# A change to a kernel

A Trainium2 kernel in raw Bass. Each change is traced through the code before it is run; then its result is given, and at the end why.

## The inputs

From the reference program:

~~~python
D_MODEL = 2048
BATCH = 1
SEQ = 256
DEPTH = 2
HEAD_DIM = 128
MIX_WIDTH = 2048
Q_BLOCK = 128
ROPE_THETA = 10000.0
EPS = 1e-6
MASKED = -1e30
FORCED = 1e9
NSA_HEADS = 8
NSA_KV_GROUPS = 2
NSA_CMP_LEN = 32
NSA_CMP_STRIDE = 16
NSA_CMP_HIDDEN = 256
NSA_SEL_LEN = 64
NSA_SEL_TOPN = 16
NSA_WINDOW = 512
DIFF_HEADS = 4
DIFF_QK_DIM = 64
DIFF_V_DIM = 128
DSA_HEADS = 12
DSA_KV_HEADS = 4
IDX_HEADS = 16
IDX_DIM = 64
DSA_TOPK_MAX = 256
MEM_HEADS = 4
MEM_LEN = 256
EVEN_SPLITS = (
    NSA_HEADS * HEAD_DIM,
    6 * NSA_KV_GROUPS * HEAD_DIM,
    NSA_HEADS * 3,
    NSA_HEADS * HEAD_DIM,
    DIFF_HEADS * 2 * DIFF_QK_DIM,
    DIFF_HEADS * 2 * DIFF_QK_DIM,
    DIFF_HEADS * DIFF_V_DIM,
    DIFF_HEADS * DIFF_V_DIM,
    MEM_HEADS * HEAD_DIM,
    MEM_HEADS * HEAD_DIM,
)
EVEN_IN = sum(EVEN_SPLITS)
ODD_IN = sum(ODD_SPLITS)
DEPTH_2 = 1
POOL_WIDTH = 1024
POOL_WINDOWS = (2, 4, 8, 16)
POOL_GROUPS = len(POOL_WINDOWS)
POOL_GROUP = POOL_WIDTH // POOL_GROUPS
def setup_inputs(seed=0):
    out = dict(first_inputs(seed))
    for name, value in second_inputs(seed + 1).items():
        if name != "x":
            out[name + "_2"] = value
    return out
def setup_inputs(seed=0):
    import zlib
    import numpy as np
    out = dict(_drawn_inputs(seed))
    spreads = {}
    factors = {'norm_gain': 3.049,
     'mem_norm_gain': 8.0,
     'mem_qk_gain': 8.0,
     'nsa_qk_gain': 8.0,
     'diff_qk_gain': 5.539,
     'diff_lambda': 7.103,
     'diff_subln_gain': 6.381,
     'dsa_qk_gain': 8.0,
     'g_mix_2': 4.806,
     'g_cross_2': 8.0,
     'g_mem_2': 8.0,
     'g_ffn_2': 64.0,
     'g_final_2': 7.839}
    for name, (base, spread) in spreads.items():
        noise = np.random.default_rng([zlib.crc32(name.encode()), seed]).standard_normal(out[name].shape)
        drawn = base * np.exp(spread * noise) if base else spread * noise
        out[name] = __import__('jax').numpy.asarray(drawn.astype(out[name].dtype))
    for name, factor in factors.items():
        out[name] = (out[name] * factor).astype(out[name].dtype)
    return out
~~~

## The kernel

This version passes the check below. Parts that the changes do not touch are left out, as marked.

~~~python
import math
from contextlib import ExitStack
import concourse.bass as bass
from concourse import mybir
import numpy as np
F32 = mybir.dt.float32
F32R = mybir.dt.float32r
BF16 = mybir.dt.bfloat16
I32 = mybir.dt.int32
U32 = mybir.dt.uint32
ALU = mybir.AluOpType
ACT = mybir.ActivationFunctionType
AX = mybir.AxisListType.X
P = 128
D = 2048
S = 256
NT = S // P
KC = D // P
DH = 128
# ... lines 20 to 22 left out
RAW = 4
COLS = 512
STEP_GZ, STEP_CI = 352, 368
N_CMP, CMP_STRIDE, CMP_LEN, CMP_HID = 15, 16, 32, 256
E1 = 128
EA_KV, EA_G, EA_Z, EB, EM, EVEN_IN = 1024, 2560, 2584, 3608, 5656, 6680
# ... lines 29 to 70 left out
        self.src, self.shape = src, shape
# ... lines 72 to 75 left out
def build_in(nc, A, out, ctx):
# ... lines 77 to 98 left out
    def W(off, *shape):
        n = int(np.prod(shape))
        assert off + n <= WORK, (off, shape)
        v = work[:, off:off + n]
        if len(shape) == 2:
            v = v.rearrange("p (a b) -> p a b", a=shape[0])
        elif len(shape) == 3:
            v = v.rearrange("p (a b c) -> p a b c", a=shape[0], b=shape[1])
        return v
# ... lines 108 to 111 left out
    evac_act = sem("evac_act")
    evac_dve = sem("evac_dve")
# ... lines 114 to 118 left out
    both = sem("both")
# ... lines 120 to 124 left out
    dve_step = sem("dve_step")
# ... lines 126 to 144 left out
    late_in = sem("late_in")
# ... lines 146 to 187 left out
    class Gemm:
        def __init__(self, w, c0, c1, dst, step=COLS, order=(0, 1, 2, 3)):
            self.step, self.order = step, order
            self.first = len(items) // 4
            self.dst = dst
            self.widths = []
            self.act0, self.dve0 = evacs[-1]
            self.adds = dst is None
            for c in range(c0, c1, step):
                n = min(step, c1 - c)
                self.widths.append(n)
                evacs.append((evacs[-1][0] + (not self.adds), evacs[-1][1] + 1))
                for j in order if c == c0 else range(4):
                    at = 4 * KC // 4 * P * c + j * P * 4 * n
                    items.append(Item(w[at:at + P * 4 * n].rearrange("(p x) -> p x", p=P), (4, n)))
    class OutGemm:
        def __init__(self, w, parts, columns):
            self.first, self.parts = len(items) // 4, parts
            self.act0, self.dve0 = evacs[-1]
            self.steps = [[(j, c, j == part[0], j == part[-1]) for c in cols for j in part]
                          for part, cols in zip(parts, columns)]
            for j, c, _, _ in self.steps[0] + self.steps[1]:
                at = 4 * KC // 4 * P * COLS * c + j * P * 4 * COLS
                items.append(Item(w[at:at + P * 4 * COLS].rearrange("(p x) -> p x", p=P), (4, COLS)))
            evacs.append((evacs[-1][0], evacs[-1][1] + 8))
        def part(self, p):
            return 4 * self.first + p * len(self.steps[0]), 4 * p, self.steps[p]
# ... lines 215 to 221 left out
    BQT, BKT = W(8192, 8, S), W(10240, 4, S)
    A_PROJ = W(11520, NT, 3608)
    AQT, AKT = W(4096, 8, S), W(6144, 4, S)
    RAWT, WINDOWS = W(10240, 4, S), Y[:, :, 0:1024]
# ... lines 226 to 231 stand in the diff
    IQT, IKZ = W(14496, 8, S), W(16544, 2, S)
    def part(name, k):
        return A[f"{name}.{k}"]
    g_memkv = [None, None]
# ... lines 236 to 240 left out
    g_akv = Gemm(part("even_w", EA_KV), 0, EA_G - EA_KV, A_PROJ[:, :, EA_KV:EA_G])
    g_b = Gemm(part("even_w", EB), 0, EM - EB, B_PROJ)
    g_aq = Gemm(part("even_w", 0), 0, EA_KV, A_PROJ[:, :, 0:EA_KV])
# ... lines 244 to 249 left out
    g_gz = Gemm(part("even_w", EA_G), 0, EB - EA_G, A_PROJ[:, :, EA_G:EB], STEP_GZ)
# ... lines 251 to 279 left out
    QTR = 32
# ... lines 281 to 291 left out
    class Turn:
        def __init__(self, blocks, split=False, dve_only=False):
            self.first, self.blocks, self.split = len(turn_counts) - 1, blocks, split
            for b, (_, outs) in enumerate(blocks):
# ... lines 296 to 303 left out
    def head_turn(srcs, dst, scale=None):
# ... lines 305 to 310 left out
    def row_turn(src, gain, quarters=(0, 1, 2, 3), shift=0):
# ... lines 312 to 329 left out
    def heads_of(t, c0, n, dh=DH):
        return [t[:, :, c0 + h * dh:c0 + (h + 1) * dh] for h in range(n)]
    def plain_units(n_heads, qT, kT, vs, dst, mask=None, causal_keys=False, kind="plain", gate=None):
        us = []
        for t in range(NT):
            for h in range(0, n_heads, 2):
                us.append(dict(tile=t, nk=(t + 1) if causal_keys else NT, kind=kind,
# ... lines 337 to 339 left out
                               dst=dst(t, h), gate=None if gate is None else gate(t, h)))
        return us
    G_MEM, G_X0, G_X1, G_MIX, G_MEM2, G_CROSS, G_FFN = range(7)
    plan = {}
# ... lines 344 to 375 left out
    KCN = W(22352, 2, P)
# ... lines 377 to 380 left out
    ROPE_C = W(23952, 256)
# ... lines 382 to 475 left out
    gsm = sb("gsm", [P, 4, P])
# ... lines 477 to 483 left out
    def _(sp):
# ... lines 485 to 487 left out
        for n in range(n_static):
# ... lines 489 to 495 left out
            dst = raw[:, n % RAW, 0:it.size]
            sp.dma_start(dst, it.src).then_inc(landed[n % RAW], 16)
# ... lines 498 to 502 left out
        for n, (what, q) in enumerate(order):
            base, src = n_static + QTR * n, uu if what == "U" else vv
            if (what, q) == ("V", HALVED):
                for k in range(2):
                    with sp.Fori(0, HLOOPS) as i:
                        for s in range(RAW):
                            sp.wait_ge(lo_done, 4 * i + (base + 16 * k + s - RAW + 1))
# ... lines 510 to 513 left out
            with sp.Fori(0, QTR // RAW) as i:
                for s in range(RAW):
                    sp.wait_ge(lo_done, 4 * i + (base + s - RAW + 1))
                    sp.dma_start(raw[:, s], src[bass.ds(4 * i + (q * QTR + s), 1)].rearrange("a p c -> p (a c)")
                                 ).then_inc(landed[s], 16)
        for t in range(NT):
            sp.wait_ge(dve_out, t + 1)
            sp.dma_start(out[0, t * P:(t + 1) * P, 1024:2048], x[:, t, 1024:2048]).then_inc(out_done, 16)
    AT_MK_ROOTS, AT_MK_HEADS, AT_MK_TURN = 2, 3, 5
# ... lines 523 to 530 stand in the diff
    AT_ROPE, AT_TURN, AT_SCORES, AT_SQUARES, AT_C_KEYS, AT_ROOTS, AT_HEADS = 13, 17, 21, 26, 30, 36, 37
    class Steps:
        def __init__(self, eng, s):
            self.eng, self.s, self.n, self.phase = eng, s, 0, 0
            self.sq = 0
# ... lines 536 to 549 left out
        def begin(self, g):
            self.slot, self.base = -1, g if isinstance(g, int) else 4 * g.first
        def until(self, slot):
            while self.slot < slot:
                yield
        def meet_at(self, slot):
            self.arrive()
            yield from self.until(slot)
            self.wait_all()
        def pair_at(self, slot):
            self.pairs += 1
            self.eng.drain().then_inc(both, 1)
            yield from self.until(slot)
            self.eng.wait_ge(both, 2 * self.pairs)
        def pair(self):
            self.pairs += 1
            self.eng.drain().then_inc(both, 1)
            self.eng.wait_ge(both, 2 * self.pairs)
        def hand(self):
            self.eng.drain().then_inc(handed, 1)
        def take(self):
            self.hands += 1
            self.eng.wait_ge(handed, self.hands)
        def side(self, program, n):
            if program is not None:
                self.slot = n - self.base
                next(program, None)
        def rest(self, program):
            self.slot = 10 ** 6
            for _ in program:
                pass
    @block.tensor
    def _(pe):
        st = Steps(pe, None)
        turns = {}
        def turn_pair(name):
            if name not in turns:
                turns[name] = [turn_steps(plan[name]), 0]
            steps, pair = turns[name]
            if name == "mem0":
                pe.wait_ge(mem_half, 32)
                if pair >= 2:
# ... lines 592 to 600 left out
            if name in ("x1", "x2"):
                pe.wait_ge(evac_dve, g_out[name == "x2"].dve0 + 4 + pair + 1)
            if name == "x3":
                pe.wait_ge(evac_dve, g_out2.dve0 + 8)
            next(steps)
            turns[name][1] += 1
        def gemm(g, side=None, turned=None, turning=None):
# ... lines 608 to 632 left out
            def emptied(i):
                if not isinstance(i, int) or g.dve0 + i - 1 > 0:
                    if not g.adds:
                        pe.wait_ge(evac_act, i + (g.act0 - 1))
                    pe.wait_ge(evac_dve, i + (g.dve0 - 1))
# ... lines 638 to 653 left out
        def out_part(g, p, rows=None, ahead=0, turning=None, side=None):
            first, sum0, steps = g.part(p)
# ... lines 656 to 658 left out
            for m, (j, c, begins, ends) in enumerate(steps):
                n = first + m
                if begins:
                    pe.wait_ge(evac_act, g.act0 - (n_sum == 0))
                    pe.wait_ge(evac_dve, g.dve0 + n_sum - 1)
# ... lines 664 to 686 left out
        def turn_steps(T):
            for b, (srcs, outs) in enumerate(T.blocks):
                n = T.first + b
                if n >= 4:
                    a, d = turn_counts[n - 3]
                    if a:
                        pe.wait_ge(turn_act, a)
                    if d:
                        pe.wait_ge(turn_dve, d)
                for i, s in enumerate(srcs):
                    rows, w = s.shape[0], s.shape[-1]
                    mm = pe.transpose(ps[0:w, 4 + n % 4, i * P:i * P + rows], s, ident[0:rows, 0:rows])
                mm.then_inc(turn_ready, 1)
                if b % 2 == 1:
                    yield
# ... lines 702 to 769 left out
        def cross_side():
            yield
            pe.wait_ge(evac_act, g_xk.act0 + 1)
            pe.wait_ge(evac_dve, g_xk.dve0 + 1)
            yield from turn_steps(plan["xk"])
        def memory_side(l):
            yield from st.until(AT_MEM_TURN + 1)
            st.take()
# ... lines 778 to 783 left out
        def qk_phases():
            for _ in range(3):
                st.meet()
        def cmp_gemm(side):
            for j in range(2):
                pe.wait_ge(evac_act, cmp_act0 - 1 + j)
                pe.wait_ge(evac_dve, cmp_dve0 - 1 + j)
# ... lines 791 to 805 left out
        def first_side():
            yield from memory_side(0)
            yield from st.until(AT_RAW)
            pe.wait_ge(evac_act, g_akv.act0 + 1)
            pe.wait_ge(evac_dve, g_akv.dve0 + 1)
# ... lines 811 to 813 left out
            st.take()
# ... lines 815 to 819 left out
            yield from st.until(AT_CH)
            attended(plan["ab"])
            pe.wait_ge(evac_act, cmp_act0 + 2)
            yield from turn_steps(plan["cht"])
            turned(plan["cht"])
            for j in range(2):
                for g in range(2):
                    for c in range(2):
                        mm = pe.matmul(ps[0:N_CMP, 7, (2 * j + g) * P:(2 * j + g + 1) * P],
                                       CHT[:, j, c, g * 16:g * 16 + N_CMP], W2[:, j, c], start=(c == 0), stop=(c == 1),
                                       skip_group_check=True)
            mm.then_inc(cmp_ready, 1)
            yield from st.until(AT_ROWS)
            st.take()
            yield from st.until(AT_KCT)
# ... lines 835 to 841 stand in the diff
            if r == 0:
                for t in range(NT):
                    for h in range(8):
                        mm = pe.matmul(ps[:, 2, t * P + h * 16:t * P + h * 16 + N_CMP], AQT[:, h, t * P:(t + 1) * P],
                                       KCT[:, h // 4, 0:N_CMP], start=(t + h == 0), stop=True, skip_group_check=True)
# ... lines 847 to 885 left out
        def index_side():
            yield from memory_side(1)
            yield from st.until(AT_TURN + 1)
            st.take()
# ... lines 890 to 905 left out
        for _ in range(3):
# ... lines 907 to 923 left out
        pe.wait_ge(evac_dve, g_out[0].dve0 + 4)
        for r, _ in enumerate(attend_steps(plan["as"])):
# ... lines 926 to 958 left out
        out_part(g_out2, 1, rows="y2", ahead=2, turning=("mem2", (3, 5, 6)))
# ... lines 960 to 972 left out
        for j in range(4):
            n = 4 * co_first + j
            pe.wait_ge(lo_done, n + 1)
            for t in range(NT):
                o = ps[:, 2 * (j % 2) + t, :]
                if j >= 2 and t == 0:
                    pe.wait_ge(evac_dve, co_dve0 + j - 1)
# ... lines 980 to 990 left out
        pe.wait_ge(evac_dve, co_dve0 + 4)
        scaled_pair(0)
        scaled_pair(1)
        def key_scores(g):
            if g == 0:
                turned(plan["sk"])
            pe.wait_ge(evac_act, pq_act0 + g + 1)
            pe.wait_ge(evac_dve, pq_dve0 + g + 1)
# ... lines 999 to 1007 left out
        for g in range(4):
            if g >= 2:
                pe.wait_ge(evac_act, pq_act0 + g - 1)
                pe.wait_ge(evac_dve, pq_dve0 + g - 1)
# ... lines 1012 to 1146 left out
    SS, RR, NEG, RSUM, RINV, LAMC, M8 = 0, 64, 132, 140, 148, 156, 168
    ANG_R, ANG_CS = W(18528, NT, 2, 16), W(19648 + 32, NT, 2, 16)
    def sm(a, n=1):
        return small[:, a:a + n]
    def hv(ap, h):
        return ap.rearrange("p (h d) -> p h d", h=h)
    def head_jobs(t, c0, n, dh, g, scale=1.0, rope=True, step=None):
        step = step or n
        return [(t[:, tile, c0 + h * dh:c0 + (h + step) * dh], step, dh, g, scale, rope, tile)
                for h in range(0, n, step) for tile in range(NT)]
    SCALE = DH ** -0.5
    J_mk = head_jobs(MKV, 0, 4, DH, 1, 1.0, False) + head_jobs(MKV1, 0, 4, DH, 2, 1.0, False)
    J_mq = head_jobs(M_PROJ, 0, 4, DH, 3, SCALE, False)
# ... lines 1160 to 1166 stand in the diff
    ROPE64 = W(23440, NT, 128)
    ROPE_IN = W(14496, NT, 256)
    ROPE64_IN = W(21632, NT, 128)
    @block.scalar
    def _(act):
        st = Steps(act, act_step)
# ... lines 1173 to 1175 left out
        def load(dst, src):
            act.dma_start(dst, src).then_inc(late_in, 16)
            late[0] += 16
        def loaded():
            act.wait_ge(late_in, late[0])
# ... lines 1181 to 1198 left out
        def turn_pair(name):
            if name not in turns:
                turns[name] = turn_steps(plan[name])
            next(turns[name])
        def gemm(g, side=None, turned=None, turning=None, rows=None):
            def evac(i):
# ... lines 1205 to 1208 left out
                dst = g.dst[1 + i][:, 0, 0:w] if isinstance(g.dst, tuple) else g.dst[:, 0, i * g.step:i * g.step + w]
                act.wait_ge(norm_r, norms[0])
                act.activation(dst, ps[:, 2 * par, 0:w], ACT.Copy, scale=sm(NR)).then_inc(evac_act, 1)
            for i in range(len(g.widths)):
                for j in range(4):
# ... lines 1214 to 1216 left out
                    if rows is not None:
# ... lines 1218 to 1225 left out
        def out_part(g, p, rows=None, fore=0, turning=None, side=None):
            first, sum0, steps = g.part(p)
            for _ in range(fore):
# ... lines 1229 to 1239 left out
        def norm_part(rows, slot, short):
# ... lines 1241 to 1244 left out
            if slot == (2 if short else 4):
                act.wait_ge(norm_var, norms[0])
                act.activation(sm(NSD, 2), sm(NSUM, 2), ACT.Sqrt).then_inc(norm_sd, 1)
# ... lines 1248 to 1250 left out
        def turn_steps(T):
            for b, (srcs, outs) in enumerate(T.blocks):
                n = T.first + b
                if T.split:
                    act.wait_ge(turn_ready, n + 1)
                    for hi, lo, (c0, c1), gain in outs:
                        act.activation(hi, ps[:, 4 + n % 4, c0:c1], ACT.Copy,
                                       scale=1.0 if gain is None else gain).then_inc(turn_act, 1)
                elif n % 2 == 0:
                    act.wait_ge(turn_ready, n + 1)
                    for dst, (r0, r1), (c0, c1), scale in outs:
                        src = ps[r0:r1, 4 + n % 4, c0:c1]
                        if len(dst.shape) == 3:
                            src = src.rearrange("p (a b) -> p a b", a=dst.shape[1])
                        act.activation(dst, src, ACT.Copy, scale=scale or 1.0).then_inc(turn_act, 1)
                if b % 2 == 1:
                    yield
# ... lines 1268 to 1296 left out
        def squares(jobs, sq=SQ):
            for j, (src, n, dh, *_, where) in enumerate(jobs):
                if sqs[0]:
                    act.wait_ge(sq_free, sqs[0])
                rows = src.shape[0]
                dst = W(sq, n * dh)[0:rows]
                if len(src.shape) == 3:
                    dst = hv(dst, n)
                act.activation(dst, src, ACT.Square).then_inc(sq_ready, 1)
                sqs[0] += 1
                if j % 2 == 1:
                    yield
        def qk(jobs, tables=(), mid=None, end=None):
# ... lines 1310 to 1315 left out
            tot = sum(j[1] for j in jobs)
# ... lines 1317 to 1329 left out
        def keys_side():
            act.wait_ge(evac_dve, g_memkv[1].dve0 + 2)
# ... lines 1332 to 1334 left out
            tot = sum(j[1] for j in J_mk)
# ... lines 1336 to 1344 left out
        def memory_side(l):
            loaded()
            act.wait_ge(evac_dve, g_m[l].dve0 + 2)
            yield from squares(J_mq)
            yield from st.pair_at(AT_MEM_ROOTS)
            tot = sum(j[1] for j in J_mq)
            act.activation(sm(SS, tot), sm(SS, tot), ACT.Sqrt)
            if l == 0:
# ... lines 1353 to 1358 left out
                load(ROPE_A, A["rope128"])
                load(PET, A["pe_t"])
                load(W2, A["cmp_w2"])
                load(ROPE_C, A["rope_cmp"])
# ... lines 1363 to 1365 left out
            loaded()
# ... lines 1367 to 1377 left out
        def first_side():
# ... lines 1379 to 1382 left out
            loaded()
            yield from st.until(AT_K - 1)
            yield from st.pair_at(AT_K)
            act.wait_ge(evac_dve, g_akv.dve0 + 3)
            yield from squares(J_ak)
            yield from st.until(AT_K_ROOTS - 1)
            yield from st.pair_at(AT_K_ROOTS)
            tot = sum(j[1] for j in J_ak)
            act.activation(sm(SS, tot), sm(SS, tot), ACT.Sqrt)
            yield from st.pair_at(AT_K_HEADS)
            yield from st.until(AT_B_SQUARES)
            act.wait_ge(evac_dve, g_b.dve0 + 2)
            yield from squares(J_b)
            yield from st.until(AT_B_ROOTS - 1)
            yield from st.pair_at(AT_B_ROOTS)
            tot = sum(j[1] for j in J_b)
            act.activation(sm(SS, tot), sm(SS, tot), ACT.Sqrt)
# ... lines 1400 to 1408 left out
            yield from turn_steps(plan["bq"])
            yield from turn_steps(plan["bk"])
            yield from st.until(AT_B)
            steps = attend_steps(plan["ab"])
# ... lines 1413 to 1422 stand in the diff
            yield from turn_steps(plan["cht"])
            yield from st.until(AT_SUB - 1)
            yield from st.pair_at(AT_SUB)
            yield from squares(J_sub)
            yield from st.until(AT_SUB_ROOTS - 1)
            yield from st.pair_at(AT_SUB_ROOTS)
            tot = sum(j[1] for j in J_sub)
            act.activation(sm(SS, tot), sm(SS, tot), ACT.Sqrt)
            silu(B_PROJ[:, :, 1536:2048])
# ... lines 1432 to 1442 stand in the diff
                                  ).then_inc(vbd_in, 16)
# ... lines 1444 to 1456 stand in the diff
                act.activation(PC, PC, ACT.Exp).then_inc(comp_exp, 1)
            if r == 6:
                act.wait_ge(comp_mm, 2)
                act.activation(PCT, ps[:, 3, 0:2 * P].rearrange("p (t k) -> p t k", t=NT), ACT.Copy
# ... lines 1461 to 1468 left out
        def pool_side():
            yield from st.until(AT_ANGLES - 1)
            loaded()
# ... lines 1472 to 1482 left out
            loaded()
# ... lines 1484 to 1486 left out
        def index_side():
            yield from memory_side(1)
            yield from st.until(AT_ROPE - 1)
            loaded()
# ... lines 1491 to 1497 left out
            for v in range(16):
# ... lines 1499 to 1502 left out
                if v % 2 == 1 and st.slot == AT_SQUARES - 1:
                    yield from st.pair_at(AT_SQUARES)
                    act.wait_ge(evac_act, g_c.act0 + 3)
                    act.wait_ge(evac_dve, g_c.dve0 + 3)
                    sums = squares(J_c, SQ_C)
                elif v % 2 == 1:
                    if st.slot in (AT_SQUARES, AT_SQUARES + 1):
                        next(sums)
                    yield
            yield from st.until(AT_C_KEYS)
            load(ROPE_IN, A["rope128"])
            act.wait_ge(evac_act, g_c.act0 + 4)
            act.wait_ge(evac_dve, g_c.dve0 + 4)
            yield from sums
            loaded()
            yield from st.until(AT_ROOTS - 1)
            yield from st.pair_at(AT_ROOTS)
            tot = sum(j[1] for j in J_c)
# ... lines 1521 to 1523 left out
            act.wait_ge(evac_dve, g_cz.dve0 + 3)
# ... lines 1525 to 1551 left out
        def hidden(j):
            act.wait_ge(item_used, 4 * cmp_first + 4 * j + 4)
            act.activation(CH[0:32, j], ps[0:32, 2 * ((cmp_first + j) % 2), 0:CMP_HID], ACT.Silu).then_inc(evac_act, 1)
# ... lines 1555 to 1565 left out
        for r, _ in enumerate(attend_steps(plan["as"])):
# ... lines 1567 to 1608 left out
        out_part(g_out2, 1, rows="y2", fore=2, turning=("mem2", (3, 5, 6)))
# ... lines 1610 to 1625 left out
        def squared(j):
            act.wait_ge(evac_dve, co_dve0 + j + 1)
# ... lines 1628 to 1638 left out
        act.activation(sm(NSD, 2), sm(NSUM, 2), ACT.Sqrt).then_inc(norm_sd, 1)
# ... lines 1640 to 1649 left out
        def pq_evac(g):
            act.wait_ge(item_used, 4 * (pq_first + g) + 4)
            act.activation(PQT[:, 4 * g:4 * g + 2], ps[:, 2 * (g % 2), :].rearrange("p (a t) -> p a t", a=2),
                           ACT.Copy).then_inc(evac_act, 1)
# ... lines 1654 to 1757 left out
        for t in range(NT):
# ... lines 1759 to 1763 left out
            act.activation(sm(138 + t), sm(136 + t), ACT.Sqrt).then_inc(fin_sd, 1)
# ... lines 1765 to 1772 left out
    def _(pool):
# ... lines 1774 to 1780 left out
    def _(dve):
        st = Steps(dve, dve_step)
# ... lines 1783 to 1807 left out
        def gemm(g, side=None, turned=None, turning=None, normed=False):
            def evac(i):
# ... lines 1810 to 1815 left out
                else:
                    dst = g.dst[1 + i][:, 1, 0:w] if isinstance(g.dst, tuple) else g.dst[:, 1, i * g.step:i * g.step + w]
                    e = dve.tensor_scalar(dst, ps[:, 2 * par + 1, 0:w], sm(NR + 1), None, ALU.mult)
                e.then_inc(evac_dve, 1)
# ... lines 1820 to 1833 left out
        def out_part(g, p, rows=None, fore=0, turning=None, side=None):
            first, sum0, steps = g.part(p)
            n_sum = sum0
            def evac(m):
# ... lines 1838 to 1841 left out
                e.then_inc(evac_dve, 1)
# ... lines 1843 to 1868 left out
        def turn_steps(T):
            for b, (srcs, outs) in enumerate(T.blocks):
                n = T.first + b
                if T.split:
                    for m, (hi, lo, (c0, c1), gain) in enumerate(outs):
                        dve.wait_ge(turn_act, turn_counts[n + 1][0])
                        src = ps[:, 4 + n % 4, c0:c1]
                        if gain is None:
                            dve.tensor_tensor(lo, src, hi.bitcast(F32), ALU.subtract).then_inc(turn_dve, 1)
                        else:
                            dve.scalar_tensor_tensor(out=lo, in0=src, scalar=gain, in1=hi.bitcast(F32),
                                                     op0=ALU.mult, op1=ALU.subtract).then_inc(turn_dve, 1)
                elif n % 2 == 1:
                    dve.wait_ge(turn_ready, n + 1)
                    for dst, (r0, r1), (c0, c1), scale in outs:
                        src = ps[r0:r1, 4 + n % 4, c0:c1]
                        if len(dst.shape) == 3:
                            src = src.rearrange("p (a b) -> p a b", a=dst.shape[1])
                        if scale:
                            dve.tensor_scalar(dst, src, scale, None, ALU.mult).then_inc(turn_dve, 1)
                        else:
                            dve.tensor_copy(dst, src).then_inc(turn_dve, 1)
                if b % 2 == 1:
                    yield
        def attend(T):
            for _ in attend_steps(T):
                pass
        def attend_steps(T):
            N = len(T.units)
            lag = 2 if T.aside and not T.rework else 3
            for r in range(N + lag):
                if r < N:
# ... lines 1901 to 1903 left out
                    dve.tensor_reduce(sm(NEG + 2 * (n % 4), 2), hv(ps[:, units[n]["bank"], 0:2 * w], 2), AX, ALU.max,
                                      negate=True).then_inc(m_ready, 1)
                if 1 <= r <= N:
# ... lines 1907 to 1910 left out
                    if u["kind"] == "dilated":
                        pb = PB[:, n % 2, :, 0:w]
                        done(dve.tensor_tensor(pb, pb, COUNT[:, u["tile"], 0:w].unsqueeze(1).broadcast_to([P, 2, w]),
# ... lines 1914 to 1929 left out
                if r >= lag:
# ... lines 1931 to 1935 left out
                    o = hv(ps[:, 7 if T.aside else n % 2, 0:nv * P], nv)
                    if u["kind"] == "gated" and not u["sets"]:
                        for i in range(2):
                            y = u["dst"][:, i * P:(i + 1) * P]
                            e = dve.scalar_tensor_tensor(out=y, in0=o[:, i], scalar=sm(RINV + c + i), in1=y,
                                                         op0=ALU.mult, op1=ALU.add)
                    elif u["kind"] == "diff":
                        e = dve.tensor_copy(u["dst"], o[:, 0])
                    else:
                        e = dve.tensor_tensor(hv(u["dst"], 2), o,
                                              sm(RINV + c, 2).unsqueeze(2).broadcast_to([P, 2, P]), ALU.mult)
                    e.then_inc(o_used, 1)
                yield
            dve.wait_ge(o_used, T.first + N)
# ... lines 1950 to 1964 stand in the diff
            dve.tensor_tensor(nb[:, :, half:dh], na[:, :, 0:half], b(Sn[:, half:dh], half), ALU.mult)
            if n * dh > 512:
                yield
            done(dve.tensor_tensor(nc_, na, b(C, dh), ALU.mult))
            done(dve.tensor_tensor(dst, nc_, nb, ALU.add))
# ... lines 1970 to 1976 stand in the diff
                sqs[0] += 1
                dve.wait_ge(sq_ready, sqs[0])
                rows = src.shape[0]
                dve.tensor_reduce(small[0:rows, SS + off:SS + off + n], hv(W(sq, n * dh)[0:rows], n), AX,
# ... lines 1981 to 1986 left out
            for (src, n, dh, *_), o in zip(jobs, offs):
                rows = src.shape[0]
                v = small[0:rows, SS + o:SS + o + n]
                dve.tensor_scalar(v, v, 1.0 / dh, EPS, ALU.mult, ALU.add)
            if at:
                yield from st.until(at[0] - 1)
                yield from st.pair_at(at[0])
                if mid:
                    mid()
                yield from st.pair_at(at[1])
            else:
                st.meet()
                if mid:
                    mid()
                st.meet()
            done(dve.reciprocal(sm(RR + off0, off - off0), sm(SS + off0, off - off0)))
            table_of = None
            for k, ((src, n, dh, g, scale, rope, where), o) in enumerate(zip(jobs, offs)):
                rows = src.shape[0]
                r = small[0:rows, RR + o:RR + o + n]
                src = src if len(src.shape) == 3 else hv(src, n)
# ... lines 2008 to 2018 stand in the diff
                        dve.tensor_tensor(tab[:, :, 0:dh], base[:, :, 0:dh], bb(gb), ALU.mult)
                        dve.tensor_tensor(tab[:, :, dh:dh + half], base[:, :, dh:dh + half], bb(gb[:, half:dh]),
                                          ALU.mult)
                        done(dve.tensor_tensor(tab[:, :, dh + half:2 * dh], base[:, :, dh + half:2 * dh],
                                               bb(gb[:, 0:half]), ALU.mult))
# ... lines 2024 to 2033 stand in the diff
                    done(dve.tensor_tensor(src, na, gsm[:, g, 0:dh].unsqueeze(1).broadcast_to([rows, n, dh]),
                                           ALU.mult))
                    if jobs is J_sub and k == len(J_sub) - 1:
                        gate_by(Y[:, :, 1024:1536], B_PROJ[:, :, 1536:2048])
            if not at:
# ... lines 2039 to 2041 left out
        def keys_side():
            yield from qk_steps(J_mk, None, None, at=(AT_MK_ROOTS, AT_MK_HEADS))
            yield from st.until(AT_MK_TURN - 1)
            yield from st.pair_at(AT_MK_TURN)
            st.hand()
# ... lines 2047 to 2052 left out
        def memory_side(l):
            yield from qk_steps(J_mq, None, None, at=(AT_MEM_ROOTS, AT_MEM_HEADS))
            yield from st.until(AT_MEM_TURN - 1)
            yield from st.pair_at(AT_MEM_TURN)
            st.hand()
# ... lines 2058 to 2062 left out
        def windows(j):
            t4 = WINDOWS[:, j].rearrange("p (l g c) -> p l g c", l=CMP_LEN, g=2)
            src = RAWT[:, 2 * j:2 * j + 2]
            for g in range(2):
                w = src[:, g].rearrange("p (c l) -> p l c", l=CMP_STRIDE)
                for h in range(2):
                    e = dve.tensor_tensor(t4[:, 16 * h:16 * h + 16, g, 0:N_CMP], w[:, :, h:h + N_CMP],
                                          PET[:, j, 16 * h:16 * h + 16].unsqueeze(2).broadcast_to([P, 16, N_CMP]),
# ... lines 2071 to 2081 left out
        def first_side():
# ... lines 2083 to 2095 left out
            yield from qk_steps(J_ak, None, ROPE_A, at=(AT_K_ROOTS, AT_K_HEADS))
# ... lines 2097 to 2100 left out
            yield from qk_steps(J_b, lambdas, None, at=(AT_B_ROOTS, AT_B_HEADS))
            yield from st.until(AT_B_TURN - 1)
            yield from st.pair_at(AT_B_TURN)
            st.hand()
# ... lines 2105 to 2109 left out
            yield from turn_steps(plan["bq"])
            yield from turn_steps(plan["bk"])
            yield from st.until(AT_B)
            steps = attend_steps(plan["ab"])
# ... lines 2114 to 2125 stand in the diff
            yield from st.pair_at(AT_SUB)
            heads = qk_steps(J_sub, None, None, at=(AT_SUB_ROOTS, AT_SUB_HEADS))
            while st.slot < AT_KCN:
                next(heads)
                yield
            next(heads)
# ... lines 2132 to 2134 left out
            for g in range(2):
                dve.tensor_copy(KCN[0:N_CMP, g], ps[0:N_CMP, 7, g * P:(g + 1) * P])
                dve.tensor_copy(VCR[0:N_CMP, g], ps[0:N_CMP, 7, (2 + g) * P:(3 + g) * P])
            st.hand()
            yield from heads
# ... lines 2140 to 2159 stand in the diff
        VB, MX = W(24752, NT, 16), W(24784, NT, 8)
        def bh8(ap):
            return ap.unsqueeze(1).broadcast_to([P, 8, N_CMP])
        def compressed(r):
            if r == 1:
                done(dve.tensor_scalar(VB, VIS, -1.0, -MASKED, ALU.add, ALU.mult))
                dve.wait_ge(comp_mm, 1)
                for t in range(NT):
                    pc = PC[:, t].rearrange("p (h c) -> p h c", h=8)[:, :, 0:N_CMP]
                    sc = ps[:, 2, t * P:(t + 1) * P].rearrange("p (h c) -> p h c", h=8)[:, :, 0:N_CMP]
                    done(dve.tensor_tensor(pc, sc, bh8(VIS[:, t, 0:N_CMP]), ALU.mult))
                    done(dve.tensor_tensor(pc, pc, bh8(VB[:, t, 0:N_CMP]), ALU.add))
                    done(dve.tensor_reduce(MX[:, t], pc, AX, ALU.max))
                    e = dve.tensor_tensor(pc, pc, MX[:, t].unsqueeze(2).broadcast_to([P, 8, N_CMP]), ALU.subtract)
                e.then_inc(comp_soft, 1)
            if r == 3:
                dve.wait_ge(comp_exp, 1)
                for t in range(NT):
                    pc = PC[:, t].rearrange("p (h c) -> p h c", h=8)
                    done(dve.tensor_tensor(pc, pc, VIS[:, t].unsqueeze(1).broadcast_to([P, 8, 16]), ALU.mult))
# ... lines 2180 to 2182 left out
                    e = dve.tensor_tensor(pc, pc, MX[:, t].unsqueeze(2).broadcast_to([P, 8, 16]), ALU.mult)
# ... lines 2184 to 2201 left out
        def rotate_part(c0):
            for t in range(NT):
                v = hv(D_PROJ[:, t, c0:c0 + 1024], 8)
                cs = ANG_CS[:, t, 0].unsqueeze(1).broadcast_to([P, 8, 16])
                sn = ANG_CS[:, t, 1].unsqueeze(1).broadcast_to([P, 8, 16])
                x1, x2 = v[:, :, 0:16], v[:, :, 16:32]
                r = [hv(W(18624 + 128 * i, 128), 8) for i in range(4)]
# ... lines 2209 to 2254 left out
        def index_side():
# ... lines 2256 to 2258 left out
            for t in range(NT):
                for h in range(2):
                    v = hv(C_PROJ[:, t, 2560 + 512 * h:3072 + 512 * h], 8)
                    rotate(v, v, 8, 64, ROPE64_IN[:, t, 0:64], ROPE64_IN[:, t, 64:128])
                    rotate(C_PROJ[:, t, 3584:3648].unsqueeze(1), IK2[:, t, 64 * h:64 * h + 64].unsqueeze(1), 1, 64,
# ... lines 2264 to 2272 left out
            st.hand()
# ... lines 2274 to 2278 left out
            for v in range(16):
# ... lines 2280 to 2285 left out
                        in1=causal[:, t] if b + i == 0 else accs[t], op0=ALU.mult, op1=ALU.add)
                    if i == 0:
                        done(e)
                e.then_inc(rel_used, 1)
# ... lines 2290 to 2296 stand in the diff
                    yield
            a, o = accs, [W(SCR + 1536, S), W(SCR, S)]
            best = [sm(M8, 8), sm(M8 + 8, 8)]
            for r in range(8):
# ... lines 2301 to 2307 left out
                if st.slot == AT_C_KEYS:
                    next(heads)
# ... lines 2310 to 2314 left out
            yield from heads
# ... lines 2316 to 2335 left out
        gemm(g_aq, side)
# ... lines 2337 to 2342 left out
        st.pair()
        for r, _ in enumerate(attend_steps(plan["as"])):
            compressed(r)
        gate_by(Y[:, :, 0:1024], A_PROJ[:, :, 2584:3608])
        st.pair()
        st.hand()
# ... lines 2349 to 2380 left out
        out_part(g_out2, 1, rows="y2", fore=2, turning=("mem2", (3, 5, 6)))
# ... lines 2382 to 2394 left out
        for j in range(4):
# ... lines 2396 to 2400 left out
            e.then_inc(evac_dve, 1)
# ... lines 2402 to 2417 left out
        def pq_evac(g):
            dve.wait_ge(item_used, 4 * (pq_first + g) + 4)
            dve.tensor_copy(PQT[:, 4 * g + 2:4 * g + 4], ps[:, 2 * (g % 2) + 1, :].rearrange("p (a t) -> p a t", a=2)
                            ).then_inc(evac_dve, 1)
# ... lines 2422 to 2507 left out
        for _ in choosing:
# ... lines 2509 to 2542 left out
        def weave(q, g):
            def step(i, s, last=False):
# ... lines 2545 to 2669 left out
    rows = [a.pop("mem_norm_gain")[None], a.pop("norm_gain")] + [
        a.pop(k) for k in ("g_mix_2", "g_mem_2", "g_cross_2", "g_ffn_2")]
# ... lines 2672 to 2678 left out
    def cut(w, step=COLS):
        rows, width = w.shape
# ... lines 2681 to 2690 left out
    for c0, c1, step in ((EM, EVEN_IN, COLS), (EB, EM, COLS), (EA_KV, EA_G, COLS), (0, EA_KV, COLS), (EA_G, EB, STEP_GZ)):
        a[f"even_w.{c0}"] = cut(w[:, c0:c1], step)
    w = a.pop("odd_w_in")[0]
    for c0, c1, step in ((OM, ODD_IN, COLS), (OI, OZ, STEP_CI), (0, OI, COLS), (OZ, OM, COLS)):
# ... lines 2695 to 2712 left out
~~~

## The check

Each version is built for the chip and then run in the instruction-level simulator with its race detector on. The run must end, and the outputs must be finite and agree with the reference within bounds. A version can fail by a data race, a semaphore race, a deadlock, NaN or inf, wrong values, a read of memory that it has not written, or a refusal by the build. The simulator fills memory that was never written with NaN and refuses most reads of bytes that still belong to an earlier tile.

## Change 1, to the kernel above

~~~diff
--- before.py
+++ after.py
@@ -226,6 +226,7 @@
     SCR = 18736
     SQ, TA, TB_ = SCR, SCR + 768, SCR + 1536
     TAB = SCR + 2304
+    AQ_SCRATCH = (4096, 4608, 6144, 6656)
     C_PROJ = W(4096, NT, 5200)
     SQ_C = 4096 + 3664
     CQT = W(14496, 12, S)
@@ -523,8 +524,9 @@
     AT_MEM_ROOTS, AT_MEM_HEADS, AT_MEM_TURN, AT_MEM = 2, 3, 4, 6
     AT_RAW, AT_K, AT_K_ROOTS, AT_K_HEADS = 13, 17, 19, 20
     AT_B_SQUARES, AT_B_ROOTS, AT_B_HEADS, AT_B_TURN, AT_B, AT_BLK = 24, 26, 27, 31, 35, 36
+    AT_AQ, AT_AQ_ROOTS, AT_AQ_HEADS = 40, 42, 43
     AT_CH, AT_SUB, AT_SUB_ROOTS, AT_SUB_HEADS, AT_KCN, AT_ROWS = 47, 48, 49, 50, 49, 52
-    AT_CMP, AT_CMP_ROOTS, AT_CMP_HEADS, AT_KCT, AT_GATES, AT_QK = 51, 54, 55, 57, 58, 60
+    AT_CMP, AT_CMP_ROOTS, AT_CMP_HEADS, AT_KCT, AT_GATES, AT_QK = 51, 52, 53, 56, 58, 57
     AT_DQ_TURN, AT_DILATED = 1, 5
     AT_C_SILU = 44
     AT_ANGLES, AT_POOL, AT_POOLED, AT_DQ, AT_DK = 6, 10, 14, 18, 26
@@ -835,7 +837,6 @@
             st.take()
             yield from turn_steps(plan["kct"])
             yield from st.until(AT_QK)
-            st.take()
             yield from turn_steps(plan["aq"])
             yield from turn_steps(plan["ak"])
         def compressed(r):
@@ -1160,7 +1161,8 @@
     J_b = head_jobs(B_PROJ, 0, 8, 64, 0, 64 ** -0.5) + head_jobs(B_PROJ, 512, 8, 64, 1)
     J_sub = head_jobs(Y, 1024, 4, DH, 2, 0.8, False)
     J_ak = head_jobs(A_PROJ, EA_KV + 512, 2, DH, 2) + head_jobs(A_PROJ, EA_KV + 1024, 2, DH, 3)
-    J_cmp_aq = [(KCN[0:N_CMP], 2, DH, 1, 1.0, True, "cmp")] + head_jobs(A_PROJ, 0, 8, DH, 0, SCALE, step=4)
+    J_aq = head_jobs(A_PROJ, 0, 8, DH, 0, SCALE, step=4)
+    J_cmp = [(KCN[0:N_CMP], 2, DH, 1, 1.0, True, "cmp")]
     ROPE_A = W(24240, NT, 256)
     J_c = head_jobs(C_PROJ, 0, 12, DH, 0, SCALE, step=6) + head_jobs(C_PROJ, 1536, 4, DH, 1)
     ROPE = ROPE_A
@@ -1413,10 +1415,28 @@
             while st.slot < AT_BLK:
                 next(steps)
                 yield
+            queries = squares(J_aq, AQ_SCRATCH[0])
             for m in range(2, 8):
                 block(m)
                 next(steps)
+                if st.slot == AT_AQ:
+                    act.wait_ge(evac_act, g_aq.act0 + 2)
+                    act.wait_ge(evac_dve, g_aq.dve0 + 2)
+                if st.slot >= AT_AQ:
+                    next(queries)
                 yield
+            while st.slot < AT_AQ_ROOTS:
+                next(queries, None)
+                yield
+            next(steps, None)
+            loaded()
+            st.pair()
+            tot = sum(j[1] for j in J_aq)
+            act.activation(sm(SS, tot), sm(SS, tot), ACT.Sqrt)
+            yield
+            next(steps, None)
+            st.pair()
+            yield
             yield from steps
             loaded()
             yield from st.until(AT_CH)
@@ -1432,11 +1452,10 @@
             yield from st.pair_at(AT_SUB_HEADS)
             yield from st.until(AT_CMP - 1)
             yield from st.pair_at(AT_CMP)
-            yield from squares(J_cmp_aq)
+            yield from squares(J_cmp)
             yield from st.until(AT_CMP_ROOTS - 1)
             yield from st.pair_at(AT_CMP_ROOTS)
-            tot = sum(j[1] for j in J_cmp_aq)
-            act.activation(sm(SS, tot), sm(SS, tot), ACT.Sqrt)
+            act.activation(sm(SS, 2), sm(SS, 2), ACT.Sqrt)
             for g in range(2):
                 for r in range(4):
                     act.dma_start(VBD[64 * g + 16 * r:64 * g + 16 * r + N_CMP, r * P:(r + 1) * P], VCR[0:N_CMP, g]
@@ -1444,13 +1463,13 @@
             yield from st.pair_at(AT_CMP_HEADS)
             yield from st.until(AT_KCT)
             yield from turn_steps(plan["kct"])
+            yield from st.until(AT_QK)
+            yield from turn_steps(plan["aq"])
+            yield from turn_steps(plan["ak"])
             yield from st.until(AT_GATES)
             act.wait_ge(evac_dve, g_gz.dve0 + 3)
             act.activation(GATE, A_PROJ[:, :, EA_G:EA_Z], ACT.Sigmoid)
             silu(A_PROJ[:, :, EA_Z:EB])
-            yield from st.until(AT_QK)
-            yield from turn_steps(plan["aq"])
-            yield from turn_steps(plan["ak"])
         def compressed(r):
             if r == 2:
                 act.wait_ge(comp_soft, 1)
@@ -1950,15 +1969,15 @@
         def rotate(*args):
             for _ in rotate_steps(*args):
                 pass
-        def rotate_steps(src, dst, n, dh, C, Sn, r=None, rows=P):
+        def rotate_steps(src, dst, n, dh, C, Sn, r=None, rows=P, ta=TA, tb=TB_):
             half = dh // 2
             if r is not None:
-                na = hv(W(TA, n * dh)[0:rows], n)
+                na = hv(W(ta, n * dh)[0:rows], n)
                 done(dve.tensor_tensor(na, src, r.unsqueeze(2).broadcast_to([rows, n, dh]), ALU.mult))
             else:
                 na = src
-            nb = hv(W(TB_, n * dh)[0:rows], n)
-            nc_ = hv(W(TA, n * dh)[0:rows], n) if r is None else dst
+            nb = hv(W(tb, n * dh)[0:rows], n)
+            nc_ = hv(W(ta, n * dh)[0:rows], n) if r is None else dst
             def b(ap, w):
                 return ap.unsqueeze(1).broadcast_to([rows, n, w])
             dve.tensor_tensor(nb[:, :, 0:half], na[:, :, half:dh], b(Sn[:, 0:half], half), ALU.mult)
@@ -1970,7 +1989,8 @@
         def qk(jobs, mid=None):
             for _ in qk_steps(jobs, mid, ROPE):
                 pass
-        def qk_steps(jobs, mid, rope_table, at=None, off0=0, sq=SQ):
+        def qk_steps(jobs, mid, rope_table, at=None, off0=0, scratch=(SQ, TA, TB_, TAB)):
+            sq, ta, tb, table = scratch
             off = off0
             offs = []
             for src, n, dh, g, scale, rope, where in jobs:
@@ -2008,11 +2028,11 @@
                 if rope:
                     if table_of != (g, where == "cmp"):
                         table_of = (g, where == "cmp")
-                        tab = W(TAB, NT, 2 * dh)
+                        tab = W(table, NT, 2 * dh)
                         gb = gsm[:, g, 0:dh]
                         base = rope_table if dh == DH else ROPE64
                         if where == "cmp":
-                            tab, base = W(TAB, 1, 2 * dh), ROPE_C.unsqueeze(1)
+                            tab, base = W(table, 1, 2 * dh), ROPE_C.unsqueeze(1)
                         tiles, half = tab.shape[1], dh // 2
                         def bb(ap):
                             return ap.unsqueeze(1).broadcast_to([P, tiles, ap.shape[-1]])
@@ -2024,10 +2044,10 @@
                         if scale != 1.0:
                             done(dve.tensor_scalar(tab, tab, scale, None, ALU.mult))
                     i = 0 if where == "cmp" else where
-                    yield from rotate_steps(src, src, n, dh, tab[0:rows, i, 0:dh], tab[0:rows, i, dh:2 * dh], r, rows)
+                    yield from rotate_steps(src, src, n, dh, tab[0:rows, i, 0:dh], tab[0:rows, i, dh:2 * dh], r, rows, ta, tb)
                     yield
                 else:
-                    na = hv(W(TA, n * dh)[0:rows], n)
+                    na = hv(W(ta, n * dh)[0:rows], n)
                     done(dve.scalar_tensor_tensor(out=na, in0=src, scalar=scale,
                                                   in1=r.unsqueeze(2).broadcast_to([rows, n, dh]),
                                                   op0=ALU.mult, op1=ALU.mult))
@@ -2114,12 +2134,17 @@
             while st.slot < AT_BLK:
                 next(steps)
                 yield
+            heads = qk_steps(J_aq, None, ROPE_A, at=(AT_AQ_ROOTS, AT_AQ_HEADS), scratch=AQ_SCRATCH)
             for m in range(2, 8):
                 block(m)
                 next(steps)
+                if st.slot >= AT_AQ:
+                    next(heads)
                 yield
-            yield from steps
-            yield from st.until(AT_CH)
+            while st.slot < AT_CH:
+                next(steps, None)
+                next(heads, None)
+                yield
             for _ in turn_steps(plan["cht"]):
                 pass
             yield from st.until(AT_SUB - 1)
@@ -2140,20 +2165,10 @@
             st.hand()
             yield from st.until(AT_CMP - 1)
             yield from st.pair_at(AT_CMP)
-            heads = qk_steps(J_cmp_aq, None, ROPE_A, at=(AT_CMP_ROOTS, AT_CMP_HEADS))
-            while st.slot < AT_CMP_HEADS:
-                next(heads)
-                yield
-            next(heads)
+            yield from qk_steps(J_cmp, None, None, at=(AT_CMP_ROOTS, AT_CMP_HEADS))
             st.hand()
-            yield
-            while st.slot < AT_KCT:
-                next(heads)
-                yield
-            for _ in turn_steps(plan["kct"]):
-                pass
-            yield from heads
-            st.hand()
+            yield from st.until(AT_KCT)
+            yield from turn_steps(plan["kct"])
             yield from st.until(AT_QK)
             yield from turn_steps(plan["aq"])
             yield from turn_steps(plan["ak"])
@@ -2290,7 +2305,7 @@
                 dve.wait_ge(rel_used, v + 1)
                 if v % 2 == 1 and st.slot == AT_SQUARES - 1:
                     yield from st.pair_at(AT_SQUARES)
-                    heads = qk_steps(J_c, None, ROPE_IN, at=(AT_ROOTS, AT_HEADS), sq=SQ_C)
+                    heads = qk_steps(J_c, None, ROPE_IN, at=(AT_ROOTS, AT_HEADS), scratch=(SQ_C, TA, TB_, TAB))
                 elif v % 2 == 1:
                     if st.slot in (AT_SQUARES, AT_SQUARES + 1):
                         next(heads)
~~~

### Trace

1. The diff, hunk by hunk.
 - `AQ_SCRATCH` gives WORK offsets 4096, 4608, 6144, 6656.
 - New slots are 40, 42, 43. CMP roots, CMP heads, KCT and QK move to 52, 53, 56, 57.
 - PE loses the `st.take()` before the `aq` turn.
 - `J_cmp_aq` splits into `J_aq` (four jobs of 4 heads) and `J_cmp` (one job).
 - ACT gets query squares, a root and two pairs inside the `ab` attention. Its Sqrt for cmp narrows to 2 columns, and turns `aq`/`ak` precede the gates.
 - DVE `rotate_steps`/`qk_steps` take scratch offsets. Query heads interleave with `ab`, and the cmp section shrinks and loses one `hand`.
 - The `J_c` call passes `(SQ_C, TA, TB_, TAB)`.

2. Scratch extents. One `J_aq` job has n*dh = 4*128 = 512 elements.
 - Squares occupy 4096..4608, ta 4608..5120, tb 6144..6656. The table, `W(table, NT, 2*dh)`, is 2*256 = 512 elements, 6656..7168.
 - These are four disjoint pieces.
 - `AQT` is 4096..6144 and `AKT` 6144..7168, first filled by turns from slot 57. `BQT`/`BKT` are 8192..11264 and `A_PROJ` starts at 11520, so all three lie outside.

3. Does the scratch hit live `B_PROJ` bytes? Its defining line is left out. If it starts at 4096 with 2048 columns per tile, the pieces are exactly columns 0:1024 of both tiles, the diff q and k. Values (1024:1536) and gate (1536:2048) are untouched. Q and k were transposed by the `bq`/`bk` turns before slot 35. ACT and DVE then waited on turns and on score results of `ab`, which PE issues later. The Trainium skill's TensorE page says matmuls start and complete in program order, so those transposes have read their sources. On that layout the question closes. The definition itself remains unseen.

4. ACT slots by hand.
 - The loop `for m in range(2, 8)` takes slots 36..41. At slot 40 (m=6) it waits `g_aq.act0 + 2` and `g_aq.dve0 + 2`, and `g_aq` has 1024/512 = 2 steps.
 - `squares` yields at j=1 and j=3, so slot 40 does jobs 0 and 1, slot 41 jobs 2 and 3.
 - No third bare `next(queries)` occurs, because the `for` loop ends at slot 41 (m=7), and slot 42 skips `while st.slot < AT_AQ_ROOTS`. No StopIteration escapes.
 - Slot 42: attention step, `loaded()`, pair, Sqrt over 16 columns. Slot 43: attention step, pair.

5. DVE slots.
 - `next(heads)` at 40 and 41 meets the squares. The yield in the sum loop is among left-out lines; the printed ACT cadence is two jobs a slot.
 - Slot 42: `pair_at(42)` increments and waits at once; `pair_at(43)` increments, then yields. Slot 43 waits.
 - Could the early second increment satisfy ACT's first wait falsely? DVE emits it only after `both >= 2*pairs` held, which already needed ACT's first increment. No.
 - Does either engine block the other? Each runs its attention step before its pair in both slots. DVE issues block, attention step and reduction in the same slot as ACT's squares, so `sq_free` is reached. No cycle.

6. Do all four rotations finish being issued before slot 47? `if n * dh > 512: yield` is false at 512, so each job costs one final yield: jobs at 43, 44, 45, 46. After job 3 only the `if not at` branch remains, and it is not taken. Leaving the generator suspended at 47 drops nothing. `table_of` stays (0, False), so the table is built once at 43.

7. Does `ab` finish? One step at 35, six at 36..41, five at 42..46: twelve calls. Diff attention has 4 heads times 2 tiles; if each is one unit, 8 units plus lag 3 make 11 yields plus the closing wait, which fits. The plan line is left out. `next(steps, None)` tolerates exhaustion, and the one-call-per-slot rate equals the old `yield from`.

8. Small columns. `J_aq` uses SS 0..15 and RR 64..79, while attention uses NEG 132, RSUM 140 and RINV 148 upward. No overlap. `J_sub` reuses SS only from slot 48, after DVE's reciprocal at 43. ACT's Sqrt at 42 precedes its pair at 43, so the reciprocal sees it.

9. Is `gsm[:, 0]` the NSA query gain at slot 43? `J_b` used slots 0 and 1 for the diff gains, so a reload is needed between. The old ACT text from slot 35 to the cmp heads has no visible gain load except what could sit in left-out helpers. The old `loaded()` stood before `AT_CH`, hence the loads were issued before the attention loop (lines 1400 to 1408 are left out). The new `loaded()` at slot 42 waits for every load issued so far, and its pair passes that to DVE. `ROPE_A` (24240..24752) was loaded in `memory_side(0)` and already used by `J_ak`. The order closes on `loaded()`.

10. Source data. Tile 0 of `A_PROJ` is evacuated by ACT, tile 1 by DVE. ACT waits on both before squaring. DVE first touches tile 0 after the pair, so the ACT write is ordered. DVE overwrites the queries only after ACT's squares, also through the pair.

11. Cmp section. DVE: slot 51 reduces, pairs at 52 and 53, then rotates. `rope_table` is None, but `where == "cmp"` replaces `base` with `ROPE_C.unsqueeze(1)` before use, and `tab` becomes `W(TAB, 1, 256)`. ACT's one job yields nothing, then `pair_at(52)`, Sqrt `sm(SS, 2)` for tot = 2, VBD DMAs, `pair_at(53)`. Both engines pass the same pairs. `VCR` was written at slot 49 and several pairs precede the DMAs.

12. Hands and takes. The old tail had DVE hands after cmp and after aq, PE takes at KCT and at QK. One of each is gone, so earlier and later counts keep their pairing. Do the `aq` transposes still see rotated data? The KCT take waits on a drain-attached increment issued after slots 43..46 on the same DVE program. The Trainium skill's PSUM page says drain waits for the engine to go idle, so all rotations are complete. Yes.

13. `AQT` over scratch and diff gate. ACT's and DVE's turn writes wait `turn_ready`, which follows that take. `gate_by(Y[:, :, 1024:1536], B_PROJ[:, :, 1536:2048])` ran in `J_sub`, before the cmp hand, and scratch reads were earlier still. The write-after-read is closed.

14. Turn order. PE, ACT and DVE all run kct, aq, ak in that order with yields at odd blocks. ACT's gates now follow all turns; neither PE nor DVE turns wait on the gates. `AT_GATES` = 58 cannot hold ACT's turns. No deadlock. The `J_c` call keeps its previous four offsets.

15. Weighing. No printed line gives a failure. The riskiest new access is ACT's Square into 4096..4608 at slot 40, closed for PE's transposes by the waits on later PE results, subject to the unseen `B_PROJ` base. Next is the gain reload, covered by the new `loaded()` before the slot 42 pair. The forecast is a pass; the remaining doubt is the left-out layout, yield and load lines.

Verdict before the run: it passes the check (chance of passing: 82 in 100).

### Result

The version passed the check. It also gave the right result on a Trainium2 chip.

## Why change 1 passed

A near version failed with a data race:

~~~text
RaceCondition: Single-core race (core 0)
READ(gsm) without proper synchronization with prior op WRITE(gsm) that updates late_in to 288, but this READ only waited on late_in >= 256. The prior op is SDMA packets on HWDGE queue of Activation (qActDynamicHW) engines 0,1,2,3,4,5,6,7,8,9,10,11,12,13,14,15 (#21 on engine 0).
Prior Instruction I-12946 : ACT DMACopy wait:S[both]>=24 out=[dt.float32@gsm_set:[[512, 128], [1, 128]]] in=[dt.float32@in_nsa_qk_gain_set:[[0, 128], [1, 128]]] queue=qActDynamicHW mode=Copy oob_is_err=True cce_op=AluOpType.bypass single_packet=False ant_dge_precooked=True  update:S[late_in]+=16
[cut]
~~~

From that version to this one:

~~~diff
--- before.py
+++ after.py
@@ -1430,4 +1430,5 @@
                 yield
             next(steps, None)
+            loaded()
             st.pair()
             tot = sum(j[1] for j in J_aq)
~~~

The fragile place is the query gain in `gsm`. The query heads now run inside the `ab` attention, and at slot 43 DVE builds their table from `gb = gsm[:, g, 0:dh]` with g = 0. That gain arrives by a DMA on the Activation queue, which signals `late_in`. In the new ACT code the wait is `loaded()`, that is `act.wait_ge(late_in, late[0])`, placed before `st.pair()` at slot 42. The pair hands the arrival on to DVE, which passes its own pairs at 42 and 43 before reading.

The near version lacks exactly that `loaded()`. Its message names the pending write, `in_nsa_qk_gain_set` into `gsm`, raising `late_in` to 288, while the read was covered only for 256. The reading instruction is cut from the message; it is likely DVE's table multiply. The `loaded()` after `yield from steps` comes later in ACT's program than both pairs, so it cannot cover that read.

The deciding rule is that data has landed only at the DMA's full semaphore count, as the Trainium skill's DMA page states. Here that means waiting for the last `late_in` target before handing over through `both`. Before the change, the heads that read this gain ran from the compressed section, behind the `loaded()` before `AT_CH`.

The trace in hindsight. The forecast was right. Step 9 decided it: it asked whether the query gain is present at slot 43 and closed on the new `loaded()` before the pair. The near run confirms that a `gsm` load was pending there. Step 3 rested on the unprinted base of `B_PROJ`, step 5 on left-out yields in the sum loop, step 7 on the unprinted plan and step 9 on unprinted load lines. The passing run settles that these caused no reported fault in the simulator, and the chip run gave the right result; neither prints the layout itself.

To carry over. When work that reads a DMA-loaded gain is moved earlier, check that the wait for that load's full count moves ahead of the handshake that releases the reader on the other engine.
